# A change to a kernel

A Trainium2 kernel in Tile for eight cores. Each change is traced through the code before it is run; then its result is given, and at the end why.

## The inputs

From the reference program:

~~~python
D_MODEL = 1024
BATCH = 1
SEQ = 1024
DEPTH = 1
CHUNK = 64
N_MIXERS = 3
N_LAYERS_A = len(range(0, DEPTH, N_MIXERS))
N_LAYERS_B = len(range(1, DEPTH, N_MIXERS))
N_LAYERS_C = len(range(2, DEPTH, N_MIXERS))
RMS_EPS = 1e-6
D_FF = 4 * D_MODEL
CONV_W = 4
GDN_DK = 128
GDN_DV = 128
GDN_HEADS = D_MODEL // GDN_DK
GDN_QK = GDN_HEADS * GDN_DK
GDN_V = GDN_HEADS * GDN_DV
GDN_CONV_CH = 2 * GDN_QK + GDN_V
GDN_IN = GDN_CONV_CH + GDN_V + 2 * GDN_HEADS
S5_GROUP = 16
S5_GROUPS = D_MODEL // S5_GROUP
S5_STATE = 64
M2_INNER = 2 * D_MODEL
M2_HEAD_DIM = 64
M2_HEADS = M2_INNER // M2_HEAD_DIM
M2_GROUPS = 8
M2_HPG = M2_HEADS // M2_GROUPS
M2_STATE = 128
M2_BC = M2_GROUPS * M2_STATE
M2_CONV_CH = M2_INNER + 2 * M2_BC
M2_IN = M2_INNER + M2_CONV_CH + M2_HEADS
kernel_name = "hybrid_gdn_s5_ssd_trunk"
~~~

The reference program's inputs, by name, type and shape, before any split over the cores:

~~~text
x: bfloat16 [1, 1024, 1024]
norm_mix_g: bfloat16 [1, 1024]
norm_mlp_g: bfloat16 [1, 1024]
mlp_w1: bfloat16 [1, 1024, 4096]
mlp_w2: bfloat16 [1, 4096, 1024]
gdn_w_in: bfloat16 [1, 1024, 4112]
gdn_conv_w: bfloat16 [1, 4, 3072]
gdn_a_log: bfloat16 [1, 8]
gdn_dt_bias: bfloat16 [1, 8]
gdn_o_norm_g: bfloat16 [1, 128]
gdn_w_out: bfloat16 [1, 1024, 1024]
s5_w_in: bfloat16 [0, 1024, 1024]
s5_lam_re: bfloat16 [0, 64, 64]
s5_lam_im: bfloat16 [0, 64, 64]
s5_log_dt: bfloat16 [0, 64]
s5_b_re: bfloat16 [0, 64, 64, 16]
s5_b_im: bfloat16 [0, 64, 64, 16]
s5_c_re: bfloat16 [0, 64, 16, 64]
s5_c_im: bfloat16 [0, 64, 16, 64]
s5_d: bfloat16 [0, 1024]
s5_w_out: bfloat16 [0, 1024, 2048]
m2_w_in: bfloat16 [0, 1024, 6176]
m2_conv_w: bfloat16 [0, 4, 4096]
m2_conv_b: bfloat16 [0, 4096]
m2_dt_bias: bfloat16 [0, 32]
m2_a_log: bfloat16 [0, 32]
m2_d: bfloat16 [0, 32]
m2_norm_g: bfloat16 [0, 2048]
m2_w_out: bfloat16 [0, 2048, 1024]
final_norm_g: bfloat16 [1024]
~~~

## The kernel

This version passes the check below.

~~~python
import numpy as np
import ml_dtypes
import concourse.bass as bass
from concourse import mybir
from contextlib import ExitStack
BF = mybir.dt.bfloat16
F32 = mybir.dt.float32
AF = mybir.ActivationFunctionType
ALU = mybir.AluOpType
GROUPS = [list(range(8))]
SET_EXP = "natural_log_exp_and_others"
SET_SILU = "silu_and_others"
def input_shard_spec():
    return {}
def _consts():
    i = np.arange(128)
    bf = ml_dtypes.bfloat16
    ident = np.eye(128)
    r_, c_ = i[:, None], i[None, :]
    masks = []
    for lv in range(7):
        b = 1 << lv
        same2 = (r_ // (2 * b)) == (c_ // (2 * b))
        low = ((r_ // b) % 2 == 1) & ((c_ // b) % 2 == 0)
        m = -(same2 & low).astype(np.float64) - ident
        masks.append(m.T if lv == 0 else m)
    strict = np.where(c_ > r_, 0.0, -1e30)
    incl = np.where(c_ >= r_, 0.0, -1e30)
    cb = np.concatenate([ident] + masks + [strict, incl], axis=1).astype(bf)
    up = (r_ <= c_).astype(np.float32)
    cf = np.concatenate([up, np.ones((128, 128)), ident], axis=1).astype(np.float32)
    return cb, cf
def kernel(tc, ins, outs):
    nc = tc.nc
    out = outs[0]
    cb_np, cf_np = _consts()
    cb_d = nc.inline_tensor(cb_np, name="cb_tab")
    cf_d = nc.inline_tensor(cf_np, name="cf_tab")
    x2 = ins["x"][0]
    w_in = ins["gdn_w_in"][0].rearrange("(k p) c -> p k c", p=128)
    pid = nc.sync.partition_id()
    NOSYNC = mybir.DependencyInfo(mybir.DependencyClass.NoSync, mybir.DependencyReason.DATA)
    act_state = {"load": None, "users": []}
    def ins_of(h):
        return getattr(h, "ins", h)
    def use_set(name):
        ld = ins_of(nc.scalar.preload_act_table_set(name))
        for u in act_state["users"]:
            tc.add_manual_dep(ld, u.name, NOSYNC, reason="table order")
        act_state["load"], act_state["users"] = ld, []
    def act(out_, in_, func, **kw):
        i = ins_of(nc.scalar.activation(out_, in_, func, **kw))
        tc.add_manual_dep(i, act_state["load"].name, NOSYNC, reason="table order")
        act_state["users"].append(i)
    with ExitStack() as es:
        es.enter_context(nc.allow_non_contiguous_dma("small column loads"))
        es.enter_context(nc.allow_low_precision("bf16 operands"))
        P = lambda name, bufs=1: es.enter_context(tc.tile_pool(name=name, bufs=bufs))
        cpool = P("const")
        wpool = P("weights")
        pm_ = P("persist")
        tmp = P("tmp", 2)
        early_cm = tc.tile_pool(name="early", bufs=1, side="right")
        early = early_cm.__enter__()
        mid_cm = tc.tile_pool(name="mid", bufs=1)
        mid = mid_cm.__enter__()
        psp = es.enter_context(tc.tile_pool(name="ps", bufs=8, space=bass.MemoryType.PSUM))
        def ps(dt=F32):
            return psp.tile([128, 512 if dt == F32 else 1024], dt, name="ps", tag="ps")
        use_set(SET_EXP)
        cb = cpool.tile([128, 10 * 128], BF, name="cb")
        cf = cpool.tile([128, 384], F32, name="cf")
        nc.scalar.dma_start(cb[:, 0:128], cb_d[:, 0:128])
        xs = {}
        def load_x(c):
            xs[c] = early.tile([128, 1024], BF, name=f"xt{c}")
            nc.sync.dma_start(xs[c][:], x2[c * 128:(c + 1) * 128, :])
        wg = [early.tile([128, 8, 128 if s < 3 else 137], BF, name=f"wg{s}") for s in range(4)]
        def load_w(s):
            nc.sync.dma_start(wg[s][:, :, 0:128], w_in[:, :, bass.ds(pid * 128 + 1024 * s, 128)])
        rows = cpool.tile([28, 128], BF, name="rows")
        nc.gpsimd.dma_start(rows[12:20, :], ins["norm_mix_g"][0].rearrange("(k p) -> k p", p=128))
        nc.gpsimd.dma_start(rows[20:28, :], ins["norm_mlp_g"][0].rearrange("(k p) -> k p", p=128))
        load_x(0)
        load_x(1)
        load_x(2)
        load_x(3)
        for s in range(3):
            nc.sync.dma_start(rows[s * 4:(s + 1) * 4, :], ins["gdn_conv_w"][0][:, bass.ds(pid * 128 + 1024 * s, 128)])
        load_w(0)
        load_w(1)
        load_w(2)
        for c in range(4, 8):
            load_x(c)
        load_w(3)
        nc.sync.dma_start(wg[3][:, :, 128:137], w_in[:, :, bass.ds(pid + 4096, 9)])
        sc2 = cpool.tile([128, 2], BF, name="sc2")
        nc.sync.dma_start(sc2[:, 0:1], ins["gdn_a_log"][0:1, bass.ds(pid, 1)].to_broadcast([128, 1]))
        nc.sync.dma_start(sc2[:, 1:2], ins["gdn_dt_bias"][0:1, bass.ds(pid, 1)].to_broadcast([128, 1]))
        nc.sync.dma_start(cb[:, 128:1280], cb_d[:, 128:1280])
        nc.sync.dma_start(cf[:], cf_d[:, :])
        gor = cpool.tile([128, 128], BF, name="gor")
        nc.sync.dma_start(gor[:], ins["gdn_o_norm_g"][0:1, :].to_broadcast([128, 128]))
        xown = cpool.tile([128, 1024], BF, name="xown")
        nc.sync.dma_start(xown[:], x2[bass.ds(pid * 128, 128), :])
        wo = wpool.tile([128, 8, 1024], BF, name="wo")
        nc.sync.dma_start(wo[:], ins["gdn_w_out"][0].rearrange("(k p) c -> p k c", p=128))
        w1 = [wpool.tile([128, 8, 1024], BF, name=f"w1_{q}") for q in range(4)]
        w1v = ins["mlp_w1"][0].rearrange("(k p) c -> p k c", p=128)
        for q in range(4):
            nc.sync.dma_start(w1[q][:], w1v[:, :, q * 1024:(q + 1) * 1024])
        gfin = cpool.tile([128, 1024], BF, name="gfin")
        nc.sync.dma_start(gfin[:], ins["final_norm_g"].rearrange("(o d) -> o d", o=1).to_broadcast([128, 1024]))
        ident = cb[:, 0:128]
        lvm = [cb[:, 128 * (1 + l):128 * (2 + l)] for l in range(7)]
        negm = cb[:, 1024:1280]
        up = cf[:, 0:128]
        ones = cf[:, 128:256]
        identf = cf[:, 256:384]
        eps6 = cpool.tile([128, 1], F32, name="eps6")
        nc.vector.memset(eps6[:], 1e-6)
        eps128 = cpool.tile([128, 1], F32, name="eps128")
        nc.vector.memset(eps128[:], 128e-6)
        hot = cpool.tile([128, 128], BF, name="hot")
        nc.vector.memset(hot[:], 0.0)
        def warm(n):
            wp = ps()
            for i in range(n):
                nc.tensor.matmul(wp[:, 0:128], hot[:], hot[:], start=True, stop=True)
        warm(34)
        ssx = cpool.tile([128, 8], F32, name="ssx")
        rx = cpool.tile([128, 8], F32, name="rx")
        xT = early.tile([128, 8, 1024], BF, name="xT")
        rrow = early.tile([128, 1024], BF, name="rrow")
        pj = early.tile([128, 3, 1027], BF, name="pj")
        for s in range(3):
            nc.vector.memset(pj[:, s, 0:3], 0.0)
        cols = cpool.tile([128, 28], F32, name="cols")
        gmix = cpool.tile([128, 8], BF, name="gmix")
        gml = cols[:, 20:28]
        dg = cpool.tile([128, 12, 128], BF, name="dg")
        def columns():
            cp_ = ps()
            nc.tensor.matmul(cp_[:, 0:28], rows[:, :], cb[0:28, 0:28], start=True, stop=True)
            nc.vector.tensor_copy(cols[:], cp_[:, 0:28])
            nc.vector.tensor_copy(gmix[:], cols[:, 12:20])
            for j in range(12):
                nc.gpsimd.tensor_scalar(dg[:, j, :], ident, cols[:, j:j + 1], None, ALU.mult)
        def scale_w(s):
            nc.vector.tensor_tensor(wg[s][:], wg[s][:], gmix[:].unsqueeze(2).to_broadcast([128, 8, wg[s].shape[2]]), ALU.mult)
        def xpose(c):
            tp = ps(BF)
            for k in range(8):
                nc.tensor.transpose(tp[:, k * 128:(k + 1) * 128], xs[c][:, k * 128:(k + 1) * 128], ident)
            nc.vector.tensor_copy(xT[:, :, c * 128:(c + 1) * 128], tp[:].rearrange("p (k t) -> p k t", k=8))
            junk = tmp.tile([128, 1024], BF, name="junk")
            nc.scalar.activation(junk[:], xs[c][:], AF.Square, accum_out=ssx[:, c:c + 1])
        def xstat(hf):
            h = slice(hf * 4, hf * 4 + 4)
            lnx = tmp.tile([128, 4], F32, name="lnx")
            act(lnx[:], ssx[:, h], AF.Ln, bias=eps6[:], scale=1.0 / 1024)
            act(rx[:, h], lnx[:], AF.Exp, scale=-0.5)
            rb = tmp.tile([128, 4], BF, name="rb")
            nc.vector.tensor_copy(rb[:], rx[:, h])
            rp = ps()
            for cc in range(4):
                nc.tensor.matmul(rp[:, cc * 128:(cc + 1) * 128], rb[:, cc:cc + 1].to_broadcast([128, 128]), ident,
                                 start=True, stop=True)
            nc.vector.tensor_copy(rrow[:, hf * 512:(hf + 1) * 512], rp[:])
        sg = pm_.tile([128, 8, 128], BF, name="sg")
        zz = cpool.tile([128, 8, 2], F32, name="zz")
        qkv = pm_.tile([128, 8, 384], BF, name="qkv")
        dtb0 = cpool.tile([128, 2], F32, name="dtb0")
        ea = cpool.tile([128, 1], F32, name="ea")
        pps = {}
        def proj(hf, s):
            ts = slice(hf * 512, hf * 512 + 512)
            if hf == 0:
                scale_w(s)
            pp = ps()
            for k in range(8):
                nc.tensor.matmul(pp[:], wg[s][:, k, :], xT[:, k, ts], start=(k == 0), stop=(k == 7))
            pps[(hf, s)] = pp
        def projx(hf, s):
            ts = slice(hf * 512, hf * 512 + 512)
            nc.vector.tensor_tensor(pj[:, s, 3 + hf * 512:3 + hf * 512 + 512], pps[(hf, s)][:], rrow[:, ts], ALU.mult)
        def conv(c):
            cp = ps()
            for s in range(3):
                for t in range(4):
                    nc.tensor.matmul(cp[:, s * 128:(s + 1) * 128], pj[:, s, c * 128 + t:c * 128 + t + 128],
                                     dg[:, s * 4 + t, :], start=(t == 0), stop=(t == 3))
            act(qkv[:, c, :], cp[:, 0:384], AF.Silu)
        GP = {}
        def gate(c):
            gp = ps()
            for k in range(8):
                nc.tensor.matmul(gp[:, 0:137], xT[:, k, c * 128:(c + 1) * 128], wg[3][:, k, :],
                                 start=(k == 0), stop=(k == 7))
            GP[c] = gp
            nc.vector.scalar_tensor_tensor(zz[:, c, :], gp[:, 128:137:8], rx[:, c:c + 1], dtb0[:], ALU.mult, ALU.add)
        def gate_silu(c):
            act(sg[:, c, :], GP[c][:, 0:128], AF.Silu, scale=rx[:, c:c + 1])
        f2 = lambda t: t.rearrange("p c t -> p (c t)")
        nke = mid.tile([128, 8, 128], BF, name="nke")
        qe = mid.tile([128, 8, 128], BF, name="qe")
        ss = cpool.tile([128, 8, 2], F32, name="ss")
        eEX = [cpool.tile([128, 16], F32, name=f"eEX{h}") for h in range(2)]
        trT = [mid.tile([128, 2, 2, 128], BF, name=f"trT{g}") for g in range(4)]
        dT = [mid.tile([128, 2, 2, 128], BF, name=f"dT{g}") for g in range(4)]
        aq = [mid.tile([128, 2, 3, 128], BF, name=f"aq{g}") for g in range(4)]
        def trk(gi):
            tp = ps(BF)
            for cc in range(2):
                for s in range(2):
                    nc.tensor.transpose(tp[:, (cc * 2 + s) * 128:(cc * 2 + s + 1) * 128],
                                        qkv[:, gi * 2 + cc, s * 128:(s + 1) * 128], ident)
            nc.vector.tensor_copy(trT[gi][:].rearrange("p c s t -> p (c s t)"), tp[:, 0:512])
        def norms(c):
            for s in range(2):
                j2 = tmp.tile([128, 128], BF, name="j2")
                qk = qkv[:, c, s * 128:(s + 1) * 128]
                nc.vector.scalar_tensor_tensor(j2[:], qk, 1.0, qk, ALU.mult, ALU.mult, accum_out=ss[:, c, s:s + 1])
        D = [dict() for _ in range(2)]
        T4 = lambda n, w=4: tmp.tile([128, w], F32, name=n)
        T8 = lambda n, w=8: cpool.tile([128, w], F32, name=n)
        lnb, GG, g = T8("lnb"), T8("GG", 16), T8("g")
        def decay_sums():
            az = cpool.tile([128, 8, 2], F32, name="az")
            nc.vector.scalar_tensor_tensor(az[:], zz[:], -1.0, zz[:], ALU.mult, ALU.max)
            act(az[:], az[:], AF.Exp, scale=-1.0)
            l1 = cpool.tile([128, 8, 2], F32, name="l1")
            act(l1[:], az[:], AF.Ln, bias=1.0)
            spa = T8("spa")
            nc.vector.scalar_tensor_tensor(spa[:], zz[:, :, 0], 0.0, l1[:, :, 0], ALU.max, ALU.add)
            nc.vector.tensor_scalar(g[:], spa[:], ea[:], -1.0, ALU.mult, ALU.mult)
            nc.vector.scalar_tensor_tensor(lnb[:], zz[:, :, 1], 0.0, l1[:, :, 1], ALU.min, ALU.subtract)
        def cumsum():
            gps = ps()
            nc.tensor.matmul(gps[:, 0:8], up, g[:], start=True, stop=True)
            nc.tensor.matmul(gps[:, 8:16], ones, g[:], start=True, stop=True)
            nc.vector.tensor_copy(GG[:], gps[:, 0:16])
        def scalars(hf):
            hs = slice(hf * 4, hf * 4 + 4)
            h8 = slice(8 + hf * 4, 12 + hf * 4)
            lss = tmp.tile([128, 4, 2], F32, name="lss")
            act(lss[:, :, 0], ss[:, hs, 0], AF.Ln, bias=eps128[:], scale=128.0)
            act(lss[:, :, 1], ss[:, hs, 1], AF.Ln, bias=eps6[:])
            EX = T4("EX", 16)
            nc.vector.scalar_tensor_tensor(EX[:, 0:8].rearrange("p (c s) -> p c s", s=2), lss[:], -0.5,
                                           GG[:, hs].unsqueeze(2).to_broadcast([128, 4, 2]), ALU.mult, ALU.add)
            t1, nb = T4("t1"), T4("nb")
            nc.vector.scalar_tensor_tensor(t1[:], lss[:, :, 1], -0.5, lnb[:, hs], ALU.mult, ALU.add)
            nc.vector.tensor_tensor(nb[:], t1[:], GG[:, hs], ALU.subtract)
            nc.vector.tensor_tensor(EX[:, 8:12], nb[:], GG[:, h8], ALU.add)
            nc.vector.tensor_copy(EX[:, 12:16], GG[:, h8])
            D[hf].update(EX=EX, nb=nb)
        def decay(gi):
            hf, c2 = gi // 2, gi % 2
            EX, nb = D[hf]["EX"], D[hf]["nb"]
            ap_ = ps()
            for cc in range(2):
                for s in range(2):
                    nc.tensor.matmul(ap_[:, cc * 256 + s * 128:cc * 256 + (s + 1) * 128], trT[gi][:, cc, 1, :],
                                     trT[gi][:, cc, 1 - s, :], start=True, stop=True)
            for cc in range(2):
                gr = ps()
                lc = c2 * 2 + cc
                nc.tensor.matmul(gr[:, 0:256], ident, negm, start=True, stop=False)
                for s in range(2):
                    nc.tensor.matmul(gr[:, s * 128:(s + 1) * 128],
                                     EX[:, lc * 2 + 1 - s:lc * 2 + 2 - s].to_broadcast([128, 128]), identf,
                                     start=False, stop=(s == 1))
                act(dT[gi][:, cc, :, :].rearrange("p s t -> p (s t)"), gr[:, 0:256], AF.Exp, bias=nb[:, lc:lc + 1])
                nc.vector.tensor_tensor(aq[gi][:, cc, 0:2, :], ap_[:, cc * 256:cc * 256 + 256].rearrange("p (s t) -> p s t", s=2),
                                        dT[gi][:, cc, :, :], ALU.mult)
                nc.vector.tensor_tensor(aq[gi][:, cc, 0, :], aq[gi][:, cc, 0, :], ident, ALU.subtract)
        def tokscale(hf):
            e = eEX[hf]
            hs = slice(hf * 4, hf * 4 + 4)
            act(e[:], D[hf]["EX"][:], AF.Exp)
            for lc in range(4):
                c = hf * 4 + lc
                q_, k_ = qkv[:, c, 0:128], qkv[:, c, 128:256]
                nc.gpsimd.tensor_scalar(nke[:, c, :], k_, e[:, lc * 2 + 1:lc * 2 + 2], -1.0, ALU.mult, ALU.mult)
                nc.gpsimd.tensor_scalar(aq[c // 2][:, c % 2, 2, :], k_, e[:, 8 + lc:9 + lc], None, ALU.mult)
                nc.gpsimd.tensor_scalar(qe[:, c, :], q_, e[:, lc * 2:lc * 2 + 1], None, ALU.mult)
            nc.gpsimd.tensor_tensor(sg[:, hs, :], sg[:, hs, :], gor[:].unsqueeze(1).to_broadcast([128, 4, 128]), ALU.mult)
        TX, Y1 = {}, {}
        def A_of(c, j):
            return aq[c // 2][:, c % 2, j, :]
        def newTX(u):
            n = len(u)
            return mid.tile([128, n, 2, 128], BF, name=f"TX{n}", tag=f"TX{n}", bufs=4 if n == 2 else 8)
        bcu = lambda m, n: m.unsqueeze(1).to_broadcast([128, n, 128])
        def inv_start(u):
            n = len(u)
            t = newTX(u)
            av = aq[u[0] // 2][:, u[0] % 2:u[0] % 2 + n, 0, :]
            nc.vector.tensor_tensor(t[:, :, 1, :], av, bcu(lvm[0], n), ALU.mult)
            tp = ps(BF)
            for i in range(n):
                nc.tensor.transpose(tp[:, i * 128:(i + 1) * 128], t[:, i, 1, :], ident)
            nc.scalar.copy(t[:, :, 0, :], tp[:, 0:128 * n].rearrange("p (c t) -> p c t", c=n))
            TX[u] = t
        def inv_y(u, l):
            n = len(u)
            yp = ps()
            for i, c in enumerate(u):
                nc.tensor.matmul(yp[:, i * 128:(i + 1) * 128], A_of(c, 0), TX[u][:, i, 0, :], start=True, stop=True)
            y1 = tmp.tile([128, n, 128], BF, name=f"y{n}", tag=f"y{n}", bufs=4)
            nc.vector.tensor_tensor(y1[:], yp[:, 0:128 * n].rearrange("p (c t) -> p c t", c=n), bcu(lvm[l], n), ALU.mult)
            Y1[u] = y1
        def inv_z(u, l):
            n = len(u)
            t, y1 = TX[u], Y1[u]
            zp = ps()
            nt = newTX(u)
            for i in range(n):
                if l < 6:
                    nc.tensor.matmul(zp[:, i * 256:i * 256 + 128], t[:, i, 1, :], y1[:, i, :], start=True, stop=True)
                nc.tensor.matmul(zp[:, i * 256 + 128:i * 256 + 256], y1[:, i, :], t[:, i, 1, :], start=True, stop=True)
            if l < 6:
                nc.scalar.copy(nt[:].rearrange("p c s t -> p (c s t)"), zp[:, 0:256 * n])
            else:
                nc.scalar.copy(nt[:, :, 1, :], zp[:, 0:256 * n].rearrange("p (c s t) -> p c s t", c=n, s=2)[:, :, 1, :])
            TX[u] = nt
        uw = [mid.tile([128, 256], BF, name=f"uw{c}") for c in range(8)]
        mr = [mid.tile([128, 256], BF, name=f"mr{c}") for c in range(8)]
        def solve_u(u):
            for i, c in enumerate(u):
                t = TX[u][:, i, 1, :]
                up_ = ps()
                nc.tensor.matmul(up_[:, 0:128], t, qkv[:, c, 256:384], start=True, stop=True)
                nc.tensor.matmul(up_[:, 128:256], t, nke[:, c, :], start=True, stop=True)
                nc.scalar.copy(uw[c][:], up_[:, 0:256])
        def solve_m(u):
            for i, c in enumerate(u):
                mp = ps()
                nc.tensor.matmul(mp[:, 0:256], uw[c][:, 128:256],
                                 aq[c // 2][:, c % 2, 1:3, :].rearrange("p s t -> p (s t)"), start=True, stop=False)
                nc.tensor.matmul(mp[:, 0:128], qe[:, c, :], ident, start=False, stop=True)
                nc.vector.tensor_copy(mr[c][:], mp[:, 0:256])
        send = mid.tile([128, 8, 128], BF, name="send")
        so = cpool.tile([128, 8], F32, name="so")
        ro = cpool.tile([128, 8], F32, name="ro")
        S, OP, OG = {}, {}, {}
        def scan_s(c):
            sp_ = ps()
            nc.tensor.matmul(sp_[:, 0:128], A_of(c, 2), uw[c][:, 0:128], start=True, stop=(c == 0))
            if c:
                nc.tensor.matmul(sp_[:, 0:128], mr[c][:, 128:256], S[c - 1][:], start=False, stop=True)
            S[c] = tmp.tile([128, 128], BF, name="S", tag="S", bufs=3)
            if c:
                nc.vector.scalar_tensor_tensor(S[c][:], S[c - 1][:], eEX[c // 4][:, 12 + c % 4:13 + c % 4], sp_[:, 0:128],
                                               ALU.mult, ALU.add)
            else:
                nc.vector.tensor_copy(S[c][:], sp_[:, 0:128])
        def scan_o(c):
            op = OP[c] = ps()
            nc.tensor.matmul(op[:, 0:128], A_of(c, 1), uw[c][:, 0:128], start=True, stop=(c == 0))
            if c:
                nc.tensor.matmul(op[:, 0:128], mr[c][:, 0:128], S[c - 1][:], start=False, stop=True)
            jk = tmp.tile([128, 128], BF, name="jk")
            nc.scalar.activation(jk[:], op[:, 0:128], AF.Square, accum_out=so[:, c:c + 1])
            lo = tmp.tile([128, 1], F32, name="lo")
            act(lo[:], so[:, c:c + 1], AF.Ln, bias=eps6[:], scale=1.0 / 128)
            act(ro[:, c:c + 1], lo[:], AF.Exp, scale=-0.5)
        def scan_g(c):
            og = OG[c] = tmp.tile([128, 128], BF, name="og", tag="og", bufs=3)
            nc.vector.scalar_tensor_tensor(og[:], OP[c][:, 0:128], ro[:, c:c + 1], sg[:, c, :], ALU.mult, ALU.mult)
        def scan_t(c):
            tp = ps(BF)
            nc.tensor.transpose(tp[:, 0:128], OG[c][:], ident)
            nc.scalar.copy(send[:, c, :], tp[:, 0:128])
        for c in range(4):
            xpose(c)
        columns()
        xstat(0)
        for s in range(3):
            proj(0, s)
            projx(0, s)
        for c in range(4, 8):
            xpose(c)
        xstat(1)
        act(ea[:], sc2[:, 0:1], AF.Exp)
        nc.vector.memset(dtb0[:, 1:2], 0.0)
        nc.vector.tensor_copy(dtb0[:, 0:1], sc2[:, 1:2])
        scale_w(3)
        for c in range(8):
            gate(c)
        decay_sums()
        use_set(SET_SILU)
        for c in range(8):
            gate_silu(c)
        for c in range(4):
            conv(c)
            norms(c)
        cumsum()
        use_set(SET_EXP)
        proj(1, 0)
        projx(1, 0)
        trk(0)
        trk(1)
        proj(1, 1)
        scalars(0)
        projx(1, 1)
        proj(1, 2)
        projx(1, 2)
        decay(0)
        decay(1)
        tokscale(0)
        use_set(SET_SILU)
        U0, U1 = (0, 1), (2, 3)
        conv(4)
        norms(4)
        inv_start(U0)
        inv_start(U1)
        conv(5)
        norms(5)
        inv_y(U0, 1)
        inv_y(U1, 1)
        conv(6)
        norms(6)
        inv_z(U0, 1)
        inv_z(U1, 1)
        conv(7)
        norms(7)
        inv_y(U0, 2)
        inv_y(U1, 2)
        use_set(SET_EXP)
        trk(2)
        trk(3)
        inv_z(U0, 2)
        inv_z(U1, 2)
        scalars(1)
        for l in range(3, 7):
            inv_y(U0, l)
            inv_y(U1, l)
            if l == 3:
                decay(2)
            if l == 4:
                decay(3)
                tokscale(1)
            inv_z(U0, l)
            inv_z(U1, l)
        early_cm.__exit__(None, None, None)
        w2v = ins["mlp_w2"][0].rearrange("(k p) c -> p k c", p=128)
        w2 = []
        def load_w2(pool, q):
            t = pool.tile([128, 4, 1024], BF, name=f"w2_{q}")
            nc.sync.dma_start(t[:], w2v[:, q * 4:(q + 1) * 4, :])
            w2.append(t)
        w2a = es.enter_context(tc.tile_pool(name="w2a", bufs=1, reuse_waits="tile", side="right"))
        for q in range(5):
            load_w2(w2a, q)
        solve_u(U0)
        solve_u(U1)
        units = [(4,), (5,), (6,), (7,)]
        for u in units:
            inv_start(u)
        fill = [lambda: solve_m(U0), lambda: (scan_s(0), scan_o(0), solve_m(U1)), lambda: (scan_s(1), scan_o(1), scan_g(0)),
                lambda: (scan_s(2), scan_o(2), scan_g(1), scan_t(0)), lambda: (scan_s(3), scan_o(3), scan_g(2), scan_t(1)),
                lambda: (scan_g(3), scan_t(2))]
        for l in range(1, 7):
            for u in units:
                inv_y(u, l)
            fill[l - 1]()
            for u in units:
                inv_z(u, l)
        scan_t(3)
        for u in units:
            solve_u(u)
        for u in units:
            solve_m(u)
        for c in range(4, 8):
            if c < 7:
                scan_s(c)
            scan_o(c)
            if c >= 5:
                scan_g(c - 1)
            if c >= 6:
                scan_t(c - 2)
        scan_g(7)
        scan_t(6)
        scan_t(7)
        warm(40)
        oall = pm_.tile([128, 8, 128], BF, name="oall")
        with tc.collective(replica_groups=GROUPS, shared_outs=[oall[:]], sems=1) as cc:
            (recv,) = cc.sems
            inc = cc.remote_dma_broadcast_einops(oall[:], send[:], remote_sem=recv, rearrange="R p S t -> S p R t")
            cc.wait_inc(recv, inc, acquire=[oall[:]])
        mid_cm.__exit__(None, None, None)
        big = es.enter_context(tc.tile_pool(name="late", bufs=1, reuse_waits="tile"))
        for q in range(5, 8):
            load_w2(big, q)
        h1 = big.tile([128, 1024], F32, name="h1")
        h1b = big.tile([128, 1024], BF, name="h1b")
        s1 = cpool.tile([128, 4], F32, name="s1")
        hT = big.tile([128, 8, 128], BF, name="hT")
        for n in range(2):
            sl = slice(n * 512, (n + 1) * 512)
            po = ps()
            nc.tensor.matmul(po[:], ident, xown[:, sl], start=True, stop=False)
            for h in range(8):
                nc.tensor.matmul(po[:], oall[:, h, :], wo[:, h, sl], start=False, stop=(h == 7))
            for m in range(2):
                nc.vector.tensor_copy(h1b[:, n * 512 + m * 256:n * 512 + (m + 1) * 256], po[:, m * 256:(m + 1) * 256])
            nc.scalar.copy(h1[:, sl], po[:])
            tp = ps(BF)
            for j in range(4):
                k = n * 4 + j
                nc.tensor.transpose(tp[:, j * 128:(j + 1) * 128], h1b[:, k * 128:(k + 1) * 128], ident)
            for j in range(4):
                k = n * 4 + j
                if j % 2:
                    nc.scalar.activation(hT[:, k, :], tp[:, j * 128:(j + 1) * 128], AF.Copy, scale=gml[:, k:k + 1])
                else:
                    nc.vector.tensor_scalar(hT[:, k, :], tp[:, j * 128:(j + 1) * 128], gml[:, k:k + 1], None, ALU.mult)
        jb = tmp.tile([128, 1024], BF, name="junk")
        nc.scalar.activation(jb[:], h1[:], AF.Square, accum_out=s1[:, 0:1])
        act(s1[:, 1:2], s1[:, 0:1], AF.Ln, bias=eps6[:], scale=1.0 / 1024)
        act(s1[:, 2:3], s1[:, 1:2], AF.Exp, scale=-1.0)
        hid = big.tile([128, 32, 128], BF, name="hid")
        for q in range(8):
            pm = ps()
            for f in range(4):
                for k in range(8):
                    c0 = (q % 2) * 512 + f * 128
                    nc.tensor.matmul(pm[:, f * 128:(f + 1) * 128], w1[q // 2][:, k, c0:c0 + 128], hT[:, k, :],
                                     start=(k == 0), stop=(k == 7))
            r = tmp.tile([128, 512], BF, name="r")
            nc.scalar.activation(r[:], pm[:], AF.Relu)
            hv = f2(hid[:, q * 4:q * 4 + 4, :])
            nc.vector.tensor_tensor(hv, r[:], r[:], ALU.mult)
        h2 = big.tile([128, 1024], F32, name="h2")
        h2g = big.tile([128, 1024], F32, name="h2g")
        fo = big.tile([128, 1024], BF, name="fo")
        s2 = cpool.tile([128, 5], F32, name="s2")
        for n in range(2):
            sl = slice(n * 512, (n + 1) * 512)
            p2 = ps()
            for f in range(32):
                nc.tensor.matmul(p2[:], hid[:, f, :], w2[f // 4][:, f % 4, sl], start=(f == 0), stop=(f == 31))
            nc.vector.scalar_tensor_tensor(h2[:, sl], p2[:], s1[:, 2:3], h1[:, sl], ALU.mult, ALU.add)
            jb2 = tmp.tile([128, 1024], BF, name="junk")
            nc.scalar.activation(jb2[:, 0:512], h2[:, sl], AF.Square, accum_out=s2[:, n:n + 1])
            nc.vector.tensor_tensor(h2g[:, sl], h2[:, sl], gfin[:, sl], ALU.mult)
        nc.vector.tensor_tensor(s2[:, 2:3], s2[:, 0:1], s2[:, 1:2], ALU.add)
        act(s2[:, 3:4], s2[:, 2:3], AF.Ln, bias=eps6[:], scale=1.0 / 1024)
        act(s2[:, 4:5], s2[:, 3:4], AF.Exp, scale=-0.5)
        nc.scalar.mul(fo[:, 0:512], h2g[:, 0:512], s2[:, 4:5])
        nc.vector.tensor_scalar(fo[:, 512:1024], h2g[:, 512:1024], s2[:, 4:5], None, ALU.mult)
        fall = w1[0]
        with tc.collective(replica_groups=GROUPS, shared_outs=[fall[:]], sems=1) as cc:
            (recv,) = cc.sems
            inc = cc.remote_dma_broadcast_einops(fall[:], fo[:], remote_sem=recv, repeat="R p f -> S p R f")
            cc.wait_inc(recv, inc, acquire=[fall[:]])
        nc.sync.dma_start(out[0].rearrange("(r p) d -> p r d", p=128), fall[:])
~~~

## The check

Each version is built for the chip and then run in the instruction-level simulator with its race detector on. The run must end, and the outputs must be finite and agree with the reference within bounds. A version can fail by a data race, a semaphore race, a deadlock, NaN or inf, wrong values, a read of memory that it has not written, or a refusal by the build. The simulator fills memory that was never written with NaN and refuses most reads of bytes that still belong to an earlier tile. Tile gives a tile its slot at its first write; tiles of one tag take their slots in the order in which the code first writes them, while other ready work may be reordered; a deadlock over slots is found when the kernel is built.

## Change 1, to the kernel above

~~~diff
--- before.py
+++ after.py
@@ -39,6 +39,7 @@
     x2 = ins["x"][0]
     w_in = ins["gdn_w_in"][0].rearrange("(k p) c -> p k c", p=128)
     pid = nc.sync.partition_id()
+    SYNC = mybir.DependencyInfo(mybir.DependencyClass.Sync, mybir.DependencyReason.DATA)
     NOSYNC = mybir.DependencyInfo(mybir.DependencyClass.NoSync, mybir.DependencyReason.DATA)
     act_state = {"load": None, "users": []}
     def ins_of(h):
@@ -79,8 +80,8 @@
         def load_w(s):
             nc.sync.dma_start(wg[s][:, :, 0:128], w_in[:, :, bass.ds(pid * 128 + 1024 * s, 128)])
         rows = cpool.tile([28, 128], BF, name="rows")
-        nc.gpsimd.dma_start(rows[12:20, :], ins["norm_mix_g"][0].rearrange("(k p) -> k p", p=128))
-        nc.gpsimd.dma_start(rows[20:28, :], ins["norm_mlp_g"][0].rearrange("(k p) -> k p", p=128))
+        nc.sync.dma_start(rows[12:20, :], ins["norm_mix_g"][0].rearrange("(k p) -> k p", p=128))
+        nc.sync.dma_start(rows[20:28, :], ins["norm_mlp_g"][0].rearrange("(k p) -> k p", p=128))
         load_x(0)
         load_x(1)
         load_x(2)
@@ -147,7 +148,11 @@
             for j in range(12):
                 nc.gpsimd.tensor_scalar(dg[:, j, :], ident, cols[:, j:j + 1], None, ALU.mult)
         def scale_w(s):
-            nc.vector.tensor_tensor(wg[s][:], wg[s][:], gmix[:].unsqueeze(2).to_broadcast([128, 8, wg[s].shape[2]]), ALU.mult)
+            if s == 1:
+                for k in range(8):
+                    nc.scalar.activation(wg[s][:, k, :], wg[s][:, k, :], AF.Copy, scale=cols[:, 12 + k:13 + k])
+            else:
+                nc.vector.tensor_tensor(wg[s][:], wg[s][:], gmix[:].unsqueeze(2).to_broadcast([128, 8, wg[s].shape[2]]), ALU.mult)
         def xpose(c):
             tp = ps(BF)
             for k in range(8):
@@ -175,8 +180,6 @@
         pps = {}
         def proj(hf, s):
             ts = slice(hf * 512, hf * 512 + 512)
-            if hf == 0:
-                scale_w(s)
             pp = ps()
             for k in range(8):
                 nc.tensor.matmul(pp[:], wg[s][:, k, :], xT[:, k, ts], start=(k == 0), stop=(k == 7))
@@ -191,16 +194,16 @@
                     nc.tensor.matmul(cp[:, s * 128:(s + 1) * 128], pj[:, s, c * 128 + t:c * 128 + t + 128],
                                      dg[:, s * 4 + t, :], start=(t == 0), stop=(t == 3))
             act(qkv[:, c, :], cp[:, 0:384], AF.Silu)
-        GP = {}
+        graw = early.tile([128, 8, 137], F32, name="graw")
         def gate(c):
             gp = ps()
             for k in range(8):
                 nc.tensor.matmul(gp[:, 0:137], xT[:, k, c * 128:(c + 1) * 128], wg[3][:, k, :],
                                  start=(k == 0), stop=(k == 7))
-            GP[c] = gp
-            nc.vector.scalar_tensor_tensor(zz[:, c, :], gp[:, 128:137:8], rx[:, c:c + 1], dtb0[:], ALU.mult, ALU.add)
-        def gate_silu(c):
-            act(sg[:, c, :], GP[c][:, 0:128], AF.Silu, scale=rx[:, c:c + 1])
+            nc.vector.tensor_scalar(graw[:, c, :], gp[:, 0:137], rx[:, c:c + 1], None, ALU.mult)
+        def gate_silu(hf):
+            hs = slice(hf * 4, hf * 4 + 4)
+            act(sg[:, hs, :], graw[:, hs, 0:128], AF.Silu)
         f2 = lambda t: t.rearrange("p c t -> p (c t)")
         nke = mid.tile([128, 8, 128], BF, name="nke")
         qe = mid.tile([128, 8, 128], BF, name="qe")
@@ -227,6 +230,7 @@
         lnb, GG, g = T8("lnb"), T8("GG", 16), T8("g")
         def decay_sums():
             az = cpool.tile([128, 8, 2], F32, name="az")
+            nc.vector.tensor_tensor(zz[:], graw[:, :, 128:137:8], dtb0[:].unsqueeze(1).to_broadcast([128, 8, 2]), ALU.add)
             nc.vector.scalar_tensor_tensor(az[:], zz[:], -1.0, zz[:], ALU.mult, ALU.max)
             act(az[:], az[:], AF.Exp, scale=-1.0)
             l1 = cpool.tile([128, 8, 2], F32, name="l1")
@@ -321,7 +325,7 @@
                     nc.tensor.matmul(zp[:, i * 256:i * 256 + 128], t[:, i, 1, :], y1[:, i, :], start=True, stop=True)
                 nc.tensor.matmul(zp[:, i * 256 + 128:i * 256 + 256], y1[:, i, :], t[:, i, 1, :], start=True, stop=True)
             if l < 6:
-                nc.scalar.copy(nt[:].rearrange("p c s t -> p (c s t)"), zp[:, 0:256 * n])
+                (nc.vector.tensor_copy if u == (7,) else nc.scalar.copy)(nt[:].rearrange("p c s t -> p (c s t)"), zp[:, 0:256 * n])
             else:
                 nc.scalar.copy(nt[:, :, 1, :], zp[:, 0:256 * n].rearrange("p (c s t) -> p c s t", c=n, s=2)[:, :, 1, :])
             TX[u] = nt
@@ -357,64 +361,78 @@
             else:
                 nc.vector.tensor_copy(S[c][:], sp_[:, 0:128])
         def scan_o(c):
-            op = OP[c] = ps()
-            nc.tensor.matmul(op[:, 0:128], A_of(c, 1), uw[c][:, 0:128], start=True, stop=(c == 0))
+            if c % 4 == 0:
+                OP[c // 4] = ps()
+            op = OP[c // 4][:, (c % 4) * 128:(c % 4 + 1) * 128]
+            nc.tensor.matmul(op, A_of(c, 1), uw[c][:, 0:128], start=True, stop=(c == 0))
             if c:
-                nc.tensor.matmul(op[:, 0:128], mr[c][:, 0:128], S[c - 1][:], start=False, stop=True)
+                nc.tensor.matmul(op, mr[c][:, 0:128], S[c - 1][:], start=False, stop=True)
             jk = tmp.tile([128, 128], BF, name="jk")
-            nc.scalar.activation(jk[:], op[:, 0:128], AF.Square, accum_out=so[:, c:c + 1])
-            lo = tmp.tile([128, 1], F32, name="lo")
-            act(lo[:], so[:, c:c + 1], AF.Ln, bias=eps6[:], scale=1.0 / 128)
-            act(ro[:, c:c + 1], lo[:], AF.Exp, scale=-0.5)
+            nc.scalar.activation(jk[:], op, AF.Square, accum_out=so[:, c:c + 1])
+        def scan_n(a, b):
+            lo = tmp.tile([128, 4], F32, name="lo")
+            act(lo[:, 0:b - a], so[:, a:b], AF.Ln, bias=eps6[:], scale=1.0 / 128)
+            act(ro[:, a:b], lo[:, 0:b - a], AF.Exp, scale=-0.5)
         def scan_g(c):
-            og = OG[c] = tmp.tile([128, 128], BF, name="og", tag="og", bufs=3)
-            nc.vector.scalar_tensor_tensor(og[:], OP[c][:, 0:128], ro[:, c:c + 1], sg[:, c, :], ALU.mult, ALU.mult)
-        def scan_t(c):
+            og = OG[c] = tmp.tile([128, 128], BF, name="og", tag="og", bufs=4)
+            nc.vector.scalar_tensor_tensor(og[:], OP[c // 4][:, (c % 4) * 128:(c % 4 + 1) * 128], ro[:, c:c + 1], sg[:, c, :],
+                                           ALU.mult, ALU.mult)
+        def scan_t(a, b):
             tp = ps(BF)
-            nc.tensor.transpose(tp[:, 0:128], OG[c][:], ident)
-            nc.scalar.copy(send[:, c, :], tp[:, 0:128])
+            n = b - a
+            for c in range(a, b):
+                nc.tensor.transpose(tp[:, (c - a) * 128:(c - a + 1) * 128], OG[c][:], ident)
+            nc.vector.tensor_copy(send[:, a:b, :].rearrange("p c t -> p (c t)"), tp[:, 0:128 * n])
+        U0, U1 = (0, 1), (2, 3)
+        units = [(4,), (5,), (6,), (7,)]
         for c in range(4):
             xpose(c)
         columns()
+        warm(10)
+        scale_w(0)
         xstat(0)
-        for s in range(3):
-            proj(0, s)
-            projx(0, s)
-        for c in range(4, 8):
-            xpose(c)
+        proj(0, 0)
+        scale_w(1)
+        scale_w(2)
+        proj(0, 1)
+        projx(0, 0)
+        xpose(4)
+        xpose(5)
+        projx(0, 1)
+        proj(0, 2)
+        xpose(6)
+        xpose(7)
+        projx(0, 2)
         xstat(1)
         act(ea[:], sc2[:, 0:1], AF.Exp)
+        use_set(SET_SILU)
+        for c in range(4):
+            conv(c)
+            norms(c)
         nc.vector.memset(dtb0[:, 1:2], 0.0)
         nc.vector.tensor_copy(dtb0[:, 0:1], sc2[:, 1:2])
         scale_w(3)
         for c in range(8):
             gate(c)
+        use_set(SET_EXP)
         decay_sums()
-        use_set(SET_SILU)
-        for c in range(8):
-            gate_silu(c)
-        for c in range(4):
-            conv(c)
-            norms(c)
-        cumsum()
-        use_set(SET_EXP)
         proj(1, 0)
         projx(1, 0)
         trk(0)
         trk(1)
+        cumsum()
         proj(1, 1)
         scalars(0)
         projx(1, 1)
-        proj(1, 2)
-        projx(1, 2)
         decay(0)
         decay(1)
         tokscale(0)
+        proj(1, 2)
+        projx(1, 2)
         use_set(SET_SILU)
-        U0, U1 = (0, 1), (2, 3)
+        inv_start(U0)
         conv(4)
         norms(4)
-        inv_start(U0)
         inv_start(U1)
         conv(5)
         norms(5)
@@ -426,6 +444,8 @@
         inv_z(U1, 1)
         conv(7)
         norms(7)
+        gate_silu(0)
+        gate_silu(1)
         inv_y(U0, 2)
         inv_y(U1, 2)
         use_set(SET_EXP)
@@ -434,57 +454,70 @@
         inv_z(U0, 2)
         inv_z(U1, 2)
         scalars(1)
-        for l in range(3, 7):
-            inv_y(U0, l)
-            inv_y(U1, l)
-            if l == 3:
-                decay(2)
-            if l == 4:
-                decay(3)
-                tokscale(1)
-            inv_z(U0, l)
-            inv_z(U1, l)
+        inv_y(U0, 3)
+        inv_y(U1, 3)
+        decay(2)
+        inv_z(U0, 3)
+        inv_z(U1, 3)
+        decay(3)
+        tokscale(1)
         early_cm.__exit__(None, None, None)
         w2v = ins["mlp_w2"][0].rearrange("(k p) c -> p k c", p=128)
         w2 = []
-        def load_w2(pool, q):
+        def load_w2(pool, q, after=None):
             t = pool.tile([128, 4, 1024], BF, name=f"w2_{q}")
-            nc.sync.dma_start(t[:], w2v[:, q * 4:(q + 1) * 4, :])
+            i = ins_of(nc.sync.dma_start(t[:], w2v[:, q * 4:(q + 1) * 4, :]))
+            if after is not None:
+                tc.add_manual_dep(i, after.name, SYNC, reason="keeps the queues free for the exchange")
             w2.append(t)
         w2a = es.enter_context(tc.tile_pool(name="w2a", bufs=1, reuse_waits="tile", side="right"))
         for q in range(5):
             load_w2(w2a, q)
-        solve_u(U0)
-        solve_u(U1)
-        units = [(4,), (5,), (6,), (7,)]
         for u in units:
             inv_start(u)
-        fill = [lambda: solve_m(U0), lambda: (scan_s(0), scan_o(0), solve_m(U1)), lambda: (scan_s(1), scan_o(1), scan_g(0)),
-                lambda: (scan_s(2), scan_o(2), scan_g(1), scan_t(0)), lambda: (scan_s(3), scan_o(3), scan_g(2), scan_t(1)),
-                lambda: (scan_g(3), scan_t(2))]
         for l in range(1, 7):
+            if l <= 3:
+                inv_y(U0, l + 3)
+                inv_y(U1, l + 3)
             for u in units:
                 inv_y(u, l)
-            fill[l - 1]()
+            if l <= 3:
+                inv_z(U0, l + 3)
+                inv_z(U1, l + 3)
             for u in units:
                 inv_z(u, l)
-        scan_t(3)
+            if l == 3:
+                solve_u(U0)
+                solve_u(U1)
+            if l == 4:
+                solve_m(U0)
+                solve_m(U1)
+                scan_s(0)
+                scan_o(0)
+            if l == 5:
+                scan_s(1)
+                scan_o(1)
+                scan_s(2)
         for u in units:
             solve_u(u)
-        for u in units:
-            solve_m(u)
+        scan_o(2)
+        scan_s(3)
+        scan_o(3)
         for c in range(4, 8):
+            solve_m((c,))
             if c < 7:
                 scan_s(c)
             scan_o(c)
-            if c >= 5:
-                scan_g(c - 1)
-            if c >= 6:
-                scan_t(c - 2)
-        scan_g(7)
-        scan_t(6)
-        scan_t(7)
-        warm(40)
+            if c == 4:
+                scan_n(0, 4)
+        for c in range(4):
+            scan_g(c)
+        scan_n(4, 8)
+        scan_t(0, 4)
+        for c in range(4, 8):
+            scan_g(c)
+        scan_t(4, 8)
+        warm(50)
         oall = pm_.tile([128, 8, 128], BF, name="oall")
         with tc.collective(replica_groups=GROUPS, shared_outs=[oall[:]], sems=1) as cc:
             (recv,) = cc.sems
@@ -492,8 +525,6 @@
             cc.wait_inc(recv, inc, acquire=[oall[:]])
         mid_cm.__exit__(None, None, None)
         big = es.enter_context(tc.tile_pool(name="late", bufs=1, reuse_waits="tile"))
-        for q in range(5, 8):
-            load_w2(big, q)
         h1 = big.tile([128, 1024], F32, name="h1")
         h1b = big.tile([128, 1024], BF, name="h1b")
         s1 = cpool.tile([128, 4], F32, name="s1")
@@ -503,7 +534,10 @@
             po = ps()
             nc.tensor.matmul(po[:], ident, xown[:, sl], start=True, stop=False)
             for h in range(8):
-                nc.tensor.matmul(po[:], oall[:, h, :], wo[:, h, sl], start=False, stop=(h == 7))
+                mm = ins_of(nc.tensor.matmul(po[:], oall[:, h, :], wo[:, h, sl], start=False, stop=(h == 7)))
+            if n == 0:
+                for q in range(5, 8):
+                    load_w2(big, q, mm)
             for m in range(2):
                 nc.vector.tensor_copy(h1b[:, n * 512 + m * 256:n * 512 + (m + 1) * 256], po[:, m * 256:(m + 1) * 256])
             nc.scalar.copy(h1[:, sl], po[:])
~~~

### Trace

1. Hunks in order.
   - A `SYNC` dependency object is added, and two `rows` DMAs move from gpsimd to sync.
   - `scale_w(1)` becomes eight ScalarE Copies, and `proj` no longer calls `scale_w`.
   - `gate` evacuates to a new F32 tile `graw` [128,8,137] in `early`. `gate_silu` takes a half and writes `sg[:, hs, :]`. `zz` is built in `decay_sums`.
   - `inv_z` for unit (7,) copies on VectorE.
   - `scan_o` packs four chunks into one PSUM tile, `scan_n` is new, `og` has 4 bufs, and `scan_t` takes a range.
   - The call sequence is reordered: `gate_silu` now comes after `conv(7)`, U0/U1 levels 4 to 6 interleave with the single units, and `early` closes sooner.
   - `load_w2` 5 to 7 waits on a matmul.

2. `rows` and `scale_w`. All 28 rows still have writers: three conv DMAs fill 0:12 and the two moved ones fill 12:28. `columns()` then writes `cols` and `gmix`, before `scale_w(0)`. The Copy with `scale=cols[:, 12+k:13+k]` uses an F32 [128,1] pointer on SBUF, which is legal on ScalarE. Each of `scale_w(0..3)` is called once, before its own first `proj` or `gate`. Nothing is scaled twice.

3. `pps`. The order is proj(0,0), proj(0,1), projx(0,0), two xposes, projx(0,1), proj(0,2), two xposes, projx(0,2). At most two projection banks are held while xposes use others of the eight. `conv(3)` reads columns up to 3·128+3+128 = 515 of `pj`, which ends exactly at 3+512, so half 0 suffices. `conv(4)` still follows `projx(1,2)`.

4. Does `graw` fit? Bytes per partition, rounded to 32: const 13088, weights 81920, persist 10240, tmp 12544 (with `og` at 1024), mid 36864. Early holds xs 16384, wg 8352, xT 16384, rrow 2048, pj 6176 and graw 4384, giving 53728. The sum is 208384. The Trainium skill gives about 208 KiB usable, so about 4,400 remain. The late stage is 117792 + 40960 + 51200 = 209952, also inside.

5. `graw` values. `gate(c)` writes all 137 columns scaled by `rx`. `decay_sums` adds `dtb0` to columns 128 and 136, the same arithmetic as the removed fused form. `dtb0` is written before the gates, and `xstat(1)` precedes `gate(4)`. The last reader of `graw` is `gate_silu(1)`, before the `early` exit.

6. Who writes `sg`, and who reads it? The writer is now `act(sg[:, hs, :], graw[:, hs, 0:128], AF.Silu)`. No hunk touches `tokscale`, whose last line remains `nc.gpsimd.tensor_tensor(sg[:, hs, :], sg[:, hs, :], gor[:]..., ALU.mult)`. In the old order `gate_silu(0..7)` ran before `cumsum`, hence before `tokscale(0)`. In the new order: `decay(0)`, `decay(1)`, `tokscale(0)`, `proj(1, 2)`, `projx(1, 2)`, `use_set(SET_SILU)`, convs 4 to 7, and only then `gate_silu(0)`, `gate_silu(1)`.

7. Could the scheduler swap these two? `tokscale(0)` traces first with hs = 0:4 and both reads and writes `sg[:, 0:4, :]`. The later Silu writes the same bytes, so it is ordered after the multiply as a write after that access. Tile keeps dependencies in traced order, so there is no route by which the Silu supplies the earlier read.

8. Does any earlier line fill `sg`? Its only lines are the allocation in `pm_` (bufs=1), `gate_silu`, `tokscale` and `scan_g`. No memset exists. The in-place multiply is therefore the first access to the slot and reads 4·128 bf16 elements per partition that no instruction wrote, which are NaN in the simulator.

9. Consequence if the run went on: `gate_silu(0)` overwrites `sg[:, 0:4]` with the plain Silu, dropping the `gor` factor for chunks 0 to 3. `tokscale(1)` comes after `gate_silu(1)`, so chunks 4 to 7 are right. The NaN would be overwritten before `scan_g(0)`, leaving finite wrong values as a second fault, met later.

10. U0/U1 levels. Level 3 runs before `inv_start` of the units, then levels 4, 5, 6 at l = 1, 2, 3, and `solve_u(U0)` follows at l == 3. TX2 has 4 slots for two old and two new; TX1 has 8 for four and four. The `y1` tag has 4 slots and four units. `solve_m` comes at l == 4, before `scan_s(1)` reads `mr[1]`.

11. `scan_o` packing. Does `start=True` for chunk c+1 damage chunk c in the same bank? The Trainium skill says `first_mm` clears bits over the bank, not data, so a finished group keeps its sum. As traced, each chunk's two matmuls are adjacent and the group is closed before the next opens; whether the scheduler could slip chunk c+1's start between them is not decided by the printed lines. ScalarE's Square on that bank is kept apart from matmuls by Tile's bank tracking.

12. `scan_n(0, 4)` follows `scan_o(4)`, and `so[:, 0:4]` is then written. `og` has 4 slots; `scan_t(0, 4)` frees them before `scan_g(4)`. `send` is fully written by two copies of 512 columns.

13. `load_w2` 5 to 7 depends on the h == 7 matmul of n == 0. That matmul needs `oall`, `wo` and `xown`, none from these DMAs, so no cycle forms. The first use of `w2[5]` is in the final stage.

14. Ranking: the read of unwritten `sg` in `tokscale(0)` is certain on every schedule and comes before any output. The missing `gor` factor would show only at the final comparison, and the bank-bit question is only possible. The expected first failure is a read of never-written memory.

Verdict before the run: it reads memory that it has not written, or goes out of bounds (chance of passing: 3 in 100).

### Result

The version read memory that it had not written, or went out of bounds.

~~~text
concourse.bass_interp.WorkerFailure: Worker process crashed during simulation: 1 (exit code 1), 2 (exit code 1), 3 (exit code 1), 4 (exit code 1), 5 (exit code 1), 6 (exit code 1), 7 (exit code 1), 8 (exit code 1)
Worker 1 raised RuntimeError: Attempt to read data for sbuf tensor sg_225 (id: 41) accessed memory that's uninitialized
(The other workers' errors are in this exception's `raised`, and on stderr.)
~~~

## Trying a fix

Steps 6 to 8 found this fault. The message's `sg_225` is the tile `sg`, read unwritten by the in-place multiply in `tokscale(0)`. The `gor` multiply must follow each half's Silu; placing it in `gate_silu` also cures step 9's lost factor.

~~~diff
--- before.py
+++ after.py
@@ -205,4 +205,5 @@
             hs = slice(hf * 4, hf * 4 + 4)
             act(sg[:, hs, :], graw[:, hs, 0:128], AF.Silu)
+            nc.gpsimd.tensor_tensor(sg[:, hs, :], sg[:, hs, :], gor[:].unsqueeze(1).to_broadcast([128, 4, 128]), ALU.mult)
         f2 = lambda t: t.rearrange("p c t -> p (c t)")
         nke = mid.tile([128, 8, 128], BF, name="nke")
@@ -290,5 +291,4 @@
                 nc.gpsimd.tensor_scalar(aq[c // 2][:, c % 2, 2, :], k_, e[:, 8 + lc:9 + lc], None, ALU.mult)
                 nc.gpsimd.tensor_scalar(qe[:, c, :], q_, e[:, lc * 2:lc * 2 + 1], None, ALU.mult)
-            nc.gpsimd.tensor_tensor(sg[:, hs, :], sg[:, hs, :], gor[:].unsqueeze(1).to_broadcast([128, 4, 128]), ALU.mult)
         TX, Y1 = {}, {}
         def A_of(c, j):
~~~

Each half of `sg` is now written by its Silu, multiplied once by `gor`, and read only later by `scan_g`. No tile or byte is added. The packed `scan_o` bank may still hide a fault, but each chunk's Square on ScalarE stands between its second matmul and the next chunk's start, which keeps the groups apart. The delayed `w2` loads remain untested, a smaller risk. Chance of passing: 86 in 100.

The patched version passed the check.

The pass confirms that `sg` is filled before the `gor` multiply and shows no further fault in the check; the patched version was not run on a chip. The patch cures the fault and adds no order beyond that need. It gives up only the early place of the first half's multiply, now after `norms(7)`; the second half's now stands earlier in the code than it did in `tokscale(1)`. Both could also stand just before `scan_g(0)`. `hs` in `tokscale` is left unused. Neither hunk was tested alone.

## Why change 1 failed

The deciding rule is the stated check: a read of memory that the version has not written fails. Before the change, `gate_silu(0..7)` stood ahead of `tokscale(0)` in the code, and that order alone protected the in-place multiply.

A chip would be harmed as well (not run): the Silu of `gate_silu(0)` overwrites the product, so chunks 0 to 3 reach `scan_g` without the `gor` factor, wrong unless those gains are one.

The trace in hindsight. The forecast before the run was right, and steps 6 to 8 decided it.

Step 4 holds on a recount: the `cpool` tiles, each rounded to 32 bytes, come to 13088, so the sum of 208384, the roughly 4,400 that remain and the late stage of 209952 all stand.

Step 11 left open whether a later chunk's start could slip between two matmuls of the packed `scan_o`. The patched version keeps that packing and passes, so the doubt did not come true in the simulator. Tile's bank tracking, which the step names, also puts each chunk's Square between its second matmul and the next chunk's first. The second fault of step 9 is absent from the patched version, where both halves are multiplied after their Silu.

To carry over. When a change moves the calls that fill a buffer, list every other access to that buffer, in-place updates inside untouched helpers included, and check that each one that reads the filled values, or updates them in place, still comes after the fill in the code's order.
